# Final RMSNorm of the expert stage: scaling of output rows shared between the Scalar, GpSimd and Vector engines

A Trainium2 kernel in raw Bass, reviewed for correctness before it was run.

## The reference

~~~python
import math
import jax, jax.numpy as jnp
from jax import lax
import numpy as np
D_MODEL = 1024
BATCH = 1
SEQ = 1024
DEPTH = 1
D_MIX = D_MODEL
S5_WIDTH = D_MIX // 2
S5_GROUP = 16
S5_GROUPS = S5_WIDTH // S5_GROUP
S5_STATE = 64
S5_MAX_RE = -1e-4
DN_HEADS = 4
DN_HEAD_DIM = 128
DN_WIDTH = DN_HEADS * DN_HEAD_DIM
DN_CONV = 5
DN_CHUNK = 64
IN_COLS = S5_WIDTH + 4 * DN_WIDTH + 4 * DN_HEADS
N_EXPERT_GROUPS = 4
EXPERTS_PER_GROUP = 8
N_EXPERTS = N_EXPERT_GROUPS * EXPERTS_PER_GROUP
TOP_K = 2
D_EXPERT = 512
MOE_BLOCK = 128
NORM_EPS = 1e-6
kernel_name = 'hybrid_s5_gdn_hier_moe_encoder'
def _rmsnorm(x, w):
    xf = x.astype(jnp.float32)
    return xf * lax.rsqrt(jnp.mean(xf * xf, axis=-1, keepdims=True) + NORM_EPS) * w.astype(jnp.float32)
def _l2norm(x):
    return x * lax.rsqrt(jnp.sum(x * x, axis=-1, keepdims=True) + NORM_EPS)
def _ssm_combine(left, right):
    a_l, b_l = left
    a_r, b_r = right
    return a_r * a_l, a_r * b_l + b_r
def _s5_scan(u, lam_re, lam_im, log_dt, b_re, b_im, c_re, c_im, reverse):
    f32 = jnp.float32
    lam = lax.complex(jnp.minimum(lam_re.astype(f32), S5_MAX_RE), lam_im.astype(f32))
    dt = jnp.exp(log_dt.astype(f32))[:, None]
    lam_bar = jnp.exp(lam * dt)
    b_bar = ((lam_bar - 1.0) / lam)[:, :, None] * lax.complex(b_re.astype(f32), b_im.astype(f32))
    bu = jnp.einsum('blgp,gnp->blgn', u.astype(jnp.complex64), b_bar)
    a = jnp.broadcast_to(lam_bar, bu.shape)
    _, state = lax.associative_scan(_ssm_combine, (a, bu), reverse=reverse, axis=1)
    c = lax.complex(c_re.astype(f32), c_im.astype(f32))
    return jnp.real(jnp.einsum('blgn,gpn->blgp', state, c))
def _s5_mixer(u, lam_re, lam_im, log_dt, b_re, b_im, c_re, c_im, d, w_glu, b_glu):
    bsz, seq, _ = u.shape
    u = u.astype(jnp.float32)
    ug = u.reshape(bsz, seq, S5_GROUPS, S5_GROUP)
    y_f = _s5_scan(ug, lam_re[0], lam_im[0], log_dt[0], b_re[0], b_im[0], c_re[0], c_im[0], False)
    y_b = _s5_scan(ug, lam_re[1], lam_im[1], log_dt[1], b_re[1], b_im[1], c_re[1], c_im[1], True)
    y = (y_f + y_b).reshape(bsz, seq, S5_WIDTH) + d * u
    y = jax.nn.gelu(y, approximate=False)
    return y * jax.nn.sigmoid(y @ w_glu + b_glu)
def _centred_dwconv(x, w):
    ch = x.shape[-1]
    pad = DN_CONV // 2
    return lax.conv_general_dilated(x, w[:, None, :], window_strides=(1,), padding=((pad, pad),),
                                    dimension_numbers=('NWC', 'WIO', 'NWC'), feature_group_count=ch)
def _gated_delta_chunked(q, k, v, g, beta):
    bsz, nh, seq, dk = q.shape
    dv = v.shape[-1]
    n_chunks = seq // DN_CHUNK
    q, k, v = [t.reshape(bsz, nh, n_chunks, DN_CHUNK, -1) for t in (q, k, v)]
    g = jnp.cumsum(g.reshape(bsz, nh, n_chunks, DN_CHUNK), axis=-1)
    beta = beta.reshape(bsz, nh, n_chunks, DN_CHUNK)
    tril = jnp.tril(jnp.ones((DN_CHUNK, DN_CHUNK), bool))
    strict = jnp.tril(jnp.ones((DN_CHUNK, DN_CHUNK), bool), -1)
    diff = g[..., :, None] - g[..., None, :]
    decay = jnp.where(tril, jnp.exp(jnp.where(tril, diff, 0.0)), 0.0)
    kb = k * beta[..., None]
    a_mat = jnp.where(strict, jnp.einsum('bhnid,bhnjd->bhnij', kb, k) * decay, 0.0)
    sys = jnp.eye(DN_CHUNK, dtype=q.dtype) + a_mat
    rhs = jnp.concatenate([v * beta[..., None], kb * jnp.exp(g)[..., None]], axis=-1)
    sol = lax.linalg.triangular_solve(sys, rhs, left_side=True, lower=True, unit_diagonal=True)
    u_c, w_c = sol[..., :dv], sol[..., dv:]
    attn = jnp.where(tril, jnp.einsum('bhnid,bhnjd->bhnij', q, k) * decay, 0.0)
    g_last = g[..., -1]
    k_dec = k * jnp.exp(g_last[..., None] - g)[..., None]
    q_dec = q * jnp.exp(g)[..., None]
    def step(state, inp):
        q_i, k_i, u_i, w_i, attn_i, gl_i = inp
        v_new = u_i - jnp.einsum('bhck,bhkv->bhcv', w_i, state)
        o_i = jnp.einsum('bhck,bhkv->bhcv', q_i, state) + jnp.einsum('bhij,bhjv->bhiv', attn_i, v_new)
        state = state * jnp.exp(gl_i)[..., None, None] + jnp.einsum('bhck,bhcv->bhkv', k_i, v_new)
        return state, o_i
    xs = tuple(jnp.moveaxis(t, 2, 0) for t in (q_dec, k_dec, u_c, w_c, attn, g_last))
    s0 = jnp.zeros((bsz, nh, dk, dv), q.dtype)
    _, o = lax.scan(step, s0, xs)
    return jnp.moveaxis(o, 0, 2).reshape(bsz, nh, seq, dv)
def _gdn_mixer(qkv, z, a_raw, b_raw, conv_w, a_log, dt_bias, norm_w):
    f32 = jnp.float32
    bsz, seq, _ = qkv.shape
    qkv = jax.nn.silu(_centred_dwconv(qkv.astype(f32), conv_w.astype(f32)))
    q, k, v = jnp.split(qkv, 3, axis=-1)
    def heads(t):
        return t.reshape(bsz, seq, DN_HEADS, DN_HEAD_DIM).transpose(0, 2, 1, 3)
    q = _l2norm(heads(q)) * DN_HEAD_DIM ** -0.5
    k = _l2norm(heads(k))
    v = heads(v)
    g = -jnp.exp(a_log.astype(f32)) * jax.nn.softplus(a_raw.astype(f32) + dt_bias.astype(f32))
    beta = jax.nn.sigmoid(b_raw.astype(f32))
    g = g.transpose(0, 2, 3, 1)
    beta = beta.transpose(0, 2, 3, 1)
    def flip(t):
        return jnp.flip(t, axis=2)
    o_f = _gated_delta_chunked(q, k, v, g[:, 0], beta[:, 0])
    o_b = flip(_gated_delta_chunked(flip(q), flip(k), flip(v), flip(g[:, 1]), flip(beta[:, 1])))
    o = (o_f + o_b).transpose(0, 2, 1, 3)
    zh = z.astype(f32).reshape(bsz, seq, DN_HEADS, DN_HEAD_DIM)
    o = o * lax.rsqrt(jnp.mean(o * o, axis=-1, keepdims=True) + NORM_EPS) * norm_w.astype(f32) * jax.nn.silu(zh)
    return o.reshape(bsz, seq, DN_WIDTH)
def _hier_moe(h, w_rg, b_rg, w_re, b_re, w_gate, w_up, w_down):
    n_tok, d = h.shape
    g_logits = h @ w_rg + b_rg
    g_prob = jax.nn.softmax(g_logits.astype(jnp.float32), axis=-1)
    _, g_sel = lax.top_k(g_logits, 1)
    p_group = jnp.take_along_axis(g_prob, g_sel, axis=-1)
    e_logits_all = jnp.einsum('td,gde->tge', h, w_re) + b_re
    e_logits = jnp.take_along_axis(e_logits_all, g_sel[:, :, None], axis=1)[:, 0]
    top_val, top_idx = lax.top_k(e_logits, TOP_K)
    gate = jax.nn.softmax(top_val.astype(jnp.float32), axis=-1) * p_group
    expert_idx = (g_sel * EXPERTS_PER_GROUP + top_idx).astype(jnp.int32)
    n_assign = n_tok * TOP_K
    n_blocks = -(-n_assign // MOE_BLOCK) + N_EXPERTS
    n_slots = n_blocks * MOE_BLOCK
    flat_e = expert_idx.reshape(-1)
    flat_tok = jnp.repeat(jnp.arange(n_tok, dtype=jnp.int32), TOP_K)
    flat_w = gate.reshape(-1)
    order = jnp.argsort(flat_e)
    e_sorted, tok_sorted, w_sorted = flat_e[order], flat_tok[order], flat_w[order]
    counts = jnp.bincount(flat_e, length=N_EXPERTS)
    padded = ((counts + MOE_BLOCK - 1) // MOE_BLOCK) * MOE_BLOCK
    pad_end = jnp.cumsum(padded)
    pad_start = pad_end - padded
    start = jnp.cumsum(counts) - counts
    dest = pad_start[e_sorted] + (jnp.arange(n_assign, dtype=jnp.int32) - start[e_sorted])
    slot_tok = jnp.zeros((n_slots,), jnp.int32).at[dest].set(tok_sorted)
    slot_w = jnp.zeros((n_slots,), jnp.float32).at[dest].set(w_sorted)
    block_start = jnp.arange(n_blocks, dtype=jnp.int32) * MOE_BLOCK
    block_expert = jnp.minimum(jnp.searchsorted(pad_end, block_start, side='right'), N_EXPERTS - 1)
    x_blocks = h[slot_tok].reshape(n_blocks, MOE_BLOCK, d)
    def expert_block(args):
        xb, e = args
        hid = jax.nn.silu(xb @ w_gate[e]) * (xb @ w_up[e])
        return hid @ w_down[e]
    y = lax.map(expert_block, (x_blocks, block_expert)).reshape(n_slots, d)
    return jnp.zeros((n_tok, d), y.dtype).at[slot_tok].add(y * slot_w[:, None])
def setup_inputs(seed: int = 0) -> dict:
    key = jax.random.key(seed)
    ks = jax.random.split(key, 32)
    f32 = jnp.float32
    def nrm(k, shape, s):
        return jax.random.normal(k, shape, f32) * s
    st = (DEPTH, 2, S5_GROUPS, S5_STATE)
    dt_gdn = jnp.exp(jax.random.uniform(ks[15], (DEPTH, 2, DN_HEADS), f32, math.log(1e-3), math.log(1e-1)))
    return {
        'x': nrm(ks[0], (BATCH, SEQ, D_MODEL), 1.0),
        'norm_mix': 1.0 + nrm(ks[1], (DEPTH, D_MODEL), 0.02),
        'w_in': nrm(ks[2], (DEPTH, D_MODEL, IN_COLS), D_MODEL ** -0.5),
        's5_lam_re': -0.5 + nrm(ks[3], st, 0.01),
        's5_lam_im': math.pi * jnp.arange(S5_STATE, dtype=f32) + nrm(ks[4], st, 0.01),
        's5_log_dt': jax.random.uniform(ks[5], (DEPTH, 2, S5_GROUPS), f32, math.log(1e-3), math.log(1e-1)),
        's5_b_re': nrm(ks[6], (DEPTH, 2, S5_GROUPS, S5_STATE, S5_GROUP), (2 * S5_GROUP) ** -0.5),
        's5_b_im': nrm(ks[7], (DEPTH, 2, S5_GROUPS, S5_STATE, S5_GROUP), (2 * S5_GROUP) ** -0.5),
        's5_c_re': nrm(ks[8], (DEPTH, 2, S5_GROUPS, S5_GROUP, S5_STATE), S5_STATE ** -0.5),
        's5_c_im': nrm(ks[9], (DEPTH, 2, S5_GROUPS, S5_GROUP, S5_STATE), S5_STATE ** -0.5),
        's5_d': nrm(ks[10], (DEPTH, S5_WIDTH), 1.0),
        's5_w_glu': nrm(ks[11], (DEPTH, S5_WIDTH, S5_WIDTH), S5_WIDTH ** -0.5),
        's5_b_glu': nrm(ks[12], (DEPTH, S5_WIDTH), 0.01),
        'gdn_conv_w': nrm(ks[13], (DEPTH, DN_CONV, 3 * DN_WIDTH), DN_CONV ** -0.5),
        'gdn_a_log': jnp.log(jax.random.uniform(ks[14], (DEPTH, 2, DN_HEADS), f32, 1.0, 16.0)),
        'gdn_dt_bias': dt_gdn + jnp.log(-jnp.expm1(-dt_gdn)),
        'gdn_norm_w': 1.0 + nrm(ks[16], (DEPTH, DN_HEAD_DIM), 0.02),
        'w_out': nrm(ks[17], (DEPTH, D_MIX, D_MODEL), D_MIX ** -0.5),
        'norm_ffn': 1.0 + nrm(ks[18], (DEPTH, D_MODEL), 0.02),
        'router_w_group': nrm(ks[19], (DEPTH, D_MODEL, N_EXPERT_GROUPS), D_MODEL ** -0.5),
        'router_b_group': nrm(ks[20], (DEPTH, N_EXPERT_GROUPS), 0.01),
        'router_w_expert': nrm(ks[21], (DEPTH, N_EXPERT_GROUPS, D_MODEL, EXPERTS_PER_GROUP), D_MODEL ** -0.5),
        'router_b_expert': nrm(ks[22], (DEPTH, N_EXPERT_GROUPS, EXPERTS_PER_GROUP), 0.01),
        'expert_w_gate': nrm(ks[23], (DEPTH, N_EXPERTS, D_MODEL, D_EXPERT), D_MODEL ** -0.5),
        'expert_w_up': nrm(ks[24], (DEPTH, N_EXPERTS, D_MODEL, D_EXPERT), D_MODEL ** -0.5),
        'expert_w_down': nrm(ks[25], (DEPTH, N_EXPERTS, D_EXPERT, D_MODEL), D_EXPERT ** -0.5),
        'norm_final': 1.0 + nrm(ks[26], (D_MODEL,), 0.02),
    }
def reference(x, norm_mix, w_in, s5_lam_re, s5_lam_im, s5_log_dt, s5_b_re, s5_b_im, s5_c_re, s5_c_im,
              s5_d, s5_w_glu, s5_b_glu, gdn_conv_w, gdn_a_log, gdn_dt_bias, gdn_norm_w, w_out, norm_ffn,
              router_w_group, router_b_group, router_w_expert, router_b_expert,
              expert_w_gate, expert_w_up, expert_w_down, norm_final):
    x = x.astype(jnp.float32)
    bsz, seq, d = x.shape
    cuts = [S5_WIDTH, S5_WIDTH + 3 * DN_WIDTH, S5_WIDTH + 4 * DN_WIDTH, S5_WIDTH + 4 * DN_WIDTH + 2 * DN_HEADS]
    for i in range(DEPTH):
        h = _rmsnorm(x, norm_mix[i])
        proj = h @ w_in[i]
        u_s5, qkv, z, a_raw, b_raw = jnp.split(proj, cuts, axis=-1)
        y_s5 = _s5_mixer(u_s5, s5_lam_re[i], s5_lam_im[i], s5_log_dt[i], s5_b_re[i], s5_b_im[i],
                         s5_c_re[i], s5_c_im[i], s5_d[i], s5_w_glu[i], s5_b_glu[i])
        y_dn = _gdn_mixer(qkv, z, a_raw.reshape(bsz, seq, 2, DN_HEADS), b_raw.reshape(bsz, seq, 2, DN_HEADS),
                          gdn_conv_w[i], gdn_a_log[i], gdn_dt_bias[i], gdn_norm_w[i])
        x = x + jnp.concatenate([y_s5, y_dn], axis=-1) @ w_out[i]
        h = _rmsnorm(x, norm_ffn[i]).reshape(bsz * seq, d)
        y = _hier_moe(h, router_w_group[i], router_b_group[i], router_w_expert[i], router_b_expert[i],
                      expert_w_gate[i], expert_w_up[i], expert_w_down[i])
        x = x + y.reshape(bsz, seq, d)
    return _rmsnorm(x, norm_final)
_drawn_inputs = setup_inputs
def setup_inputs(seed=0):
    import zlib
    import numpy as np
    out = dict(_drawn_inputs(seed))
    spreads = {}
    factors = {'s5_lam_re': 200.0,
     's5_b_glu': 50.311,
     'gdn_norm_w': 2.944,
     'router_b_group': 21.38,
     'router_b_expert': 12.147,
     'norm_final': 22.061,
     's5_lam_im': 38.912,
     's5_log_dt': 36.544,
     's5_b_re': 49.784,
     's5_b_im': 49.912,
     's5_c_re': 46.064,
     's5_c_im': 50.976,
     'norm_ffn': 3.438}
    for name, (base, spread) in spreads.items():
        noise = np.random.default_rng([zlib.crc32(name.encode()), seed]).standard_normal(out[name].shape)
        drawn = base * np.exp(spread * noise) if base else spread * noise
        out[name] = __import__('jax').numpy.asarray(drawn.astype(out[name].dtype))
    for name, factor in factors.items():
        out[name] = (out[name] * factor).astype(out[name].dtype)
    return out
~~~

## The kernel before

This version passed the check below.

Parts that the change does not touch are left out, as marked.

~~~python
from contextlib import ExitStack, contextmanager
import math
import concourse.bass as bass
from concourse import mybir
F32 = mybir.dt.float32
F32R = mybir.dt.float32r
I32 = mybir.dt.int32
U32 = mybir.dt.uint32
ALU = mybir.AluOpType
ACT = mybir.ActivationFunctionType
AX = mybir.AxisListType
P = 128
D = 1024
L = 1024
KT = D // P
TT = L // P
H = 4
DH = 128
DW = H * DH
S5W = 512
NG = 32
GC = 16
NS = 64
# ... lines 24 to 26 left out
IN_COLS = 2576
EPS = 1e-6
NEXP = 32
NGRP = 4
EPG = 8
DE = 512
MAXB = L * 2 // P + NEXP - 1
TWO_PI = 2.0 * math.pi
MAGIC = 1.5 * 2.0 ** 23
BIG = 1.0e30
# ... lines 37 to 45 left out
class Core:
# ... lines 47 to 49 left out
    def sb(self, name, shape, dt=F32, side="left"):
        return self.stack.enter_context(self.nc.sbuf_tensor(name, shape, dt, side=side))
    def ps(self, name, shape, dt=F32):
        return self.stack.enter_context(self.nc.psum_tensor(name, shape, dt))
    def sem(self, name):
        self.sems.append(self.nc.alloc_semaphore(name))
# ... lines 56 to 98 left out
def in_projection(nc, core, c, a, out, tb, y_dram, filled, s5_dram, g_dram, z_dram):
# ... lines 100 to 131 left out
    S = {n: core.sem("pj_" + n) for n in names}
# ... lines 133 to 140 left out
    NJ = 12
    ZC = 528
    ZH = ZC // 2
    CONV = 2 * KT
# ... lines 145 to 173 left out
    with nc.Block() as block:
# ... lines 175 to 458 left out
        def _(dve):
# ... lines 460 to 472 left out
            for half in range(2):
# ... lines 474 to 479 left out
                for t in range(4 * half, 4 * half + 4):
                    dve.tensor_scalar(xs[:, t, :], xs[:, t, :], ms[:, t:t + 1], None, ALU.mult).then_inc(S["x_h"], 1)
            lo_rows(0)
            for n in range(3):
# ... lines 484 to 515 left out
            for j in range(NJ):
# ... lines 517 to 553 left out
                for i in scaled_in.get(j, ()):
                    dve.wait_ge(S["rows_out"], i + 1)
                    scale = nrs[:, i // 4, i % 4, :].rearrange("p (t o) -> p t o", o=1).broadcast_to([P, TT, P])
                    dve.tensor_tensor(head_rows(i), head_rows(i), scale, ALU.mult).then_inc(S["scaled"], 1)
def scratch(nc, name, shape, dt=F32, side="left"):
    with ExitStack() as s:
# ... lines 560 to 576 left out
class gates:
# ... lines 578 to 624 left out
    def softplus(self, act):
# ... lines 626 to 628 left out
        act.wait_ge(s, 1)
        act.activation(t2[:], t2[:], ACT.Exp, scale=-1.0).then_inc(s, 1)
        act.wait_ge(s, 2)
        act.activation(t2[:], t2[:], ACT.Ln, bias=1.0).then_inc(s, 1)
        act.activation(par[:, 1, :], par[:, 1, :], ACT.Exp).then_inc(s, 1)
        act.activation(self.tb["beta"][:], self.xb, ACT.Sigmoid).then_inc(s, 1)
    def factors(self, act):
# ... lines 636 to 667 left out
def delta_net(nc, core, c, a, out, tb, o_sum, a_dram, x_dram, g_dram, s5_dram, x1, tab_ld):
# ... lines 669 to 675 left out
    NB = 2 * H * 8
# ... lines 677 to 682 left out
    X = [core.ps(f"bank_x{d}", [P, H, P]) for d in range(2)]
    Y = [core.ps(f"bank_y{d}", [P, H, P]) for d in range(2)]
    V = [core.ps(f"bank_v{d}", [P, H, P]) for d in range(2)]
    O = [core.ps(f"bank_o{d}", [P, H, P]) for d in range(2)]
    names = ("kk kq absd decay masked amat attn alev t16 tt16 z zc dd tt t tt6 ks r solved vn vdec vb qs o_part "
             "av kv o o_added state a_out blk_ld tc_ld t_out").split()
    S = {n: [core.sem(f"dn_{n}{d}") for d in range(2)] for n in names}
# ... lines 690 to 704 left out
    HALF = (slice(0, 64), slice(64, 128))
# ... lines 706 to 713 left out
    with nc.Block() as block:
        @block.sync
        def _(sp):
# ... lines 717 to 759 left out
            for t in range(TT):
# ... lines 761 to 768 left out
                if t == 3:
                    for j in range(S5_EARLY):
                        sp.dma_start(s5_early(x1)[j], s5_dram[j]).then_inc(tab_ld[j], 16)
        @block.tensor
        def _(pe):
# ... lines 774 to 941 left out
        def _(act):
# ... lines 943 to 945 left out
            for name, t, d in delta_schedule():
                b, up = t % 2, early(d)
                if name == "decay":
# ... lines 949 to 953 left out
                    wait("absd", d, t + 1)
                    act.activation(e_b[d][:, b], e_b[d][:, b], ACT.Exp, scale=-1.0).then_inc(S["decay"][d], 1)
                elif name in ("z4", "z5"):
                    n = 3 * t + (1 if name == "z4" else 2)
# ... lines 958 to 1032 left out
COOKED = (("B", 2 * 2 * NP5 * GC), ("C", 2 * 2 * NP5 * GC), ("pw", 2 * (T5 + 1) * 2 * NP5),
          ("npi", (T5 + 1) * 2 * NP5), ("tau", 2 * NP5))
COOKED_COLS = sum(n for _, n in COOKED)
# ... lines 1036 to 1045 left out
class s5_discretised:
    def __init__(self, core, c, a, space, results, rho, banks):
        DJ = 2 * NP5
# ... lines 1049 to 1055 left out
        BC = take(2 * DJ * GC + 8 * P)
# ... lines 1057 to 1067 left out
    N_LD = 2 + 1 + 2 + 16
    RE, DTC, AR, TH, TN, EM, EE, SN, SH, DR, DI, MM, T1, T2, QR, QI, TAU = range(17)
    def loads(self, eng):
# ... lines 1071 to 1076 left out
        for i, n in enumerate(("s5_c_re", "s5_c_im")):
            for d in range(2):
                for half in range(2):
                    src = a[n][0, d].rearrange("(h j a) p n -> h a j p n", h=2, a=2)[half]
                    for x in range(2):
                        dst = self.Cn[:, 4 * i + 2 * d + half, NS * x:NS * x + NS]
                        eng.dma_start(dst, src[x]).then_inc(ld, 16)
    def turn(self, pe):
        DJ, ident = 2 * NP5, self.c["ident"]
        pe.wait_ge(self.ld, 16 * self.N_LD)
# ... lines 1087 to 1093 left out
    def act_part(self, act, part):
# ... lines 1095 to 1101 left out
        elif part == 1:
            act.wait_ge(self.made["ar"], 1)
            act.activation(s[:, self.TN], s[:, self.AR], ACT.Tanh, scale=0.5).then_inc(self.acts, 1)
        elif part == 2:
            act.wait_ge(self.made["theta"], 1)
            act.activation(s[:, self.SN], s[:, self.TH], ACT.Sin).then_inc(self.acts, 1)
            act.activation(s[:, self.SH], s[:, self.TH], ACT.Sin, scale=0.5).then_inc(self.acts, 1)
        elif part == 3:
            C = s5_cooked(self.cooked)["C"]
# ... lines 1111 to 1225 left out
class s5_tables:
    HJ = NP5 // 2
# ... lines 1228 to 1283 left out
    def store(self, pool):
        S = self.S
# ... lines 1286 to 1315 left out
    def turn_E(self, pe, u):
        S = self.S
# ... lines 1318 to 1332 left out
    def multiply(self, pe, u):
        S = self.S
# ... lines 1335 to 1345 left out
    def E_out(self, act, u):
        S = self.S
        for n in range(4 * u, 4 * u + 4):
            slot, turn = n % len(self.stage), n // len(self.stage)
            act.wait_ge(S["turned"], n + 1)
            if turn:
                act.wait_ge(self.e_st[slot], 16 * turn)
            act.activation(self.stage[slot], self.banks[n % 4], ACT.Copy).then_inc(S["turned_out"], 1)
    def u_out(self, act, m):
        S = self.S
# ... lines 1356 to 1375 left out
    def twiddle(self, act, u):
        S = self.S
        sn, cs = self.a_pair(u)
        act.wait_ge(S["angles"], u + 1)
        act.activation(cs, sn, ACT.Abs).then_inc(S["twiddled"], 1)
        act.activation(self.negated(u), sn, ACT.Sin, scale=-6.283185).then_inc(S["twiddled"], 1)
        act.wait_ge(S["twiddled"], 4 * u + 2)
        act.activation(sn, sn, ACT.Sin, scale=6.283185).then_inc(S["twiddled"], 1)
        act.activation(cs, cs, ACT.Sin, scale=-6.283185, bias=self.half_pi[:, 0:1]).then_inc(S["twiddled"], 1)
    def kernel(self, act, u):
        S = self.S
        KK = self.KK[u // 2]
# ... lines 1388 to 1404 left out
    def begin(self, dve):
        S = self.S
# ... lines 1407 to 1433 left out
    def angles(self, dve, u):
        S = self.S
# ... lines 1436 to 1448 left out
    def make_BD(self, dve, u):
        S = self.S
# ... lines 1451 to 1459 left out
    def make_G(self, dve, u):
        S = self.S
# ... lines 1462 to 1489 left out
    def kernel_middle(self, dve, hf):
        S, KK = self.S, self.KK[hf]
# ... lines 1492 to 1499 left out
S5_EARLY = 3
def s5_early(x1):
    free = x1[:].rearrange("p t n -> p (t n)")
    return [free[:, S5_COLS * n:S5_COLS * (n + 1)] for n in range(S5_EARLY)]
def s5_ring(tab, x1):
    return s5_early(x1) + [tab[:, n, :] for n in range(S5_RING - S5_EARLY)]
def load_s5_row(sp, S_ld, ring, s5_dram, j):
    sp.dma_start(ring[j % S5_RING], s5_dram[j]).then_inc(S_ld[j % S5_RING], 16)
def s5_and_projection(nc, core, c, a, s5_dram, ring, tab_ld, rho, yT, x1, wo, wo_hi, wo_lo, o_sum, after_sum, z_dram, ydn,
                      logits, h_dram, filled):
    NR = NGRP + NEXP
# ... lines 1511 to 1543 left out
    S = {n: core.sem("s5m_" + n) for n in names}
    names = "w_ld x_ld w_hi y_hi w_lo y_lo par mm x1 sq ms rt rs h turned hT lg store0 store1".split()
    Q = {n: core.sem("op_" + n) for n in names}
# ... lines 1547 to 1549 left out
    PIECES = [(k, half) for first in (4, 0) for k in range(first, first + 4) for half in range(2)]
# ... lines 1551 to 1562 left out
    with nc.Block() as block:
        @block.sync
        def _(sp):
# ... lines 1566 to 1578 left out
            for t in range(4, TT):
                sp.wait_ge(S["gated"], H * (t - 3))
                sp.dma_start(zr[:, t % 4, :], z_dram[t]).then_inc(z_ld[t % 4], 16)
            sp.dma_start(x1[:], a["x"].rearrange("b (t p) d -> p (b t) d", p=P)).then_inc(Q["x_ld"], 16)
            with nc.allow_non_contiguous_dma(reason="small parameters"):
                sp.dma_start(wr[:, :, 0:NGRP], a["router_w_group"][0].rearrange("(k p) n -> p k n", p=P)
                             ).then_inc(Q["par"], 16)
                for g in range(NGRP):
                    sp.dma_start(wr[:, :, NGRP + EPG * g:NGRP + EPG * (g + 1)],
                                 a["router_w_expert"][0, g].rearrange("(k p) n -> p k n", p=P)
                                 ).then_inc(Q["par"], 16)
                sp.dma_start(br[:, 0:NGRP], a["router_b_group"].partition_broadcast(P)).then_inc(Q["par"], 16)
                sp.dma_start(br[:, NGRP:], a["router_b_expert"].rearrange("o g e -> o (g e)")
                             .partition_broadcast(P)).then_inc(Q["par"], 16)
            sp.wait_ge(S["gated_turned"], TT)
            sp.dma_start(nf, a["norm_ffn"].partition_broadcast(P)).then_inc(Q["par"], 16)
            for t in range(TT):
                sp.wait_ge(Q["h"], t + 1)
# ... lines 1597 to 1601 left out
        def _(pe):
# ... lines 1603 to 1653 left out
            def project(t):
                if t < 2:
                    pe.wait_ge(S["gate"], t + 3)
                else:
                    pe.wait_ge(Q["x1"], t - 1)
                for n, (k, half) in enumerate(PIECES):
                    if n % 8 == 0:
# ... lines 1661 to 1681 left out
            def logit(t):
                pe.wait_ge(Q["par"], 16 * 8)
                pe.wait_ge(Q["hT"], 2 * t + 2)
                for k in range(KT):
# ... lines 1686 to 1722 left out
        def _(dve):
# ... lines 1724 to 1754 left out
            dve.wait_ge(S["roots"], 1)
            dve.reciprocal(rs[:], rt[:]).then_inc(S["means"], 1)
            dve.wait_ge(S["means"], 2)
            for t in range(TT):
# ... lines 1759 to 1773 left out
            for t in range(TT):
                dve.wait_ge(Q["mm"], t + 1)
                dve.tensor_tensor(x1[:, t, :], x1[:, t, :], mm_ps[:, t % 2].rearrange("p a n -> p (a n)"), ALU.add
                                  ).then_inc(Q["x1"], 1)
                dve.wait_ge(Q["sq"], t + 1)
                dve.tensor_scalar(stats["ms"][:, t:t + 1], stats["ss"][:, t:t + 1], 1.0 / D, EPS, ALU.mult, ALU.add
                                  ).then_inc(Q["ms"], 1)
                dve.wait_ge(Q["rt"], t + 1)
                dve.reciprocal(stats["rs"][:, t:t + 1], stats["rt"][:, t:t + 1]).then_inc(Q["rs"], 1)
                dve.wait_ge(Q["rs"], t + 1)
                dve.wait_ge(Q["par"], 16 * 8)
                if t >= 2:
                    dve.wait_ge(store[t % 2], 16 * (t // 2))
# ... lines 1787 to 1790 left out
            dve.tensor_tensor(logits[:], lg_ps[:, 0:TT * NR].rearrange("p (t n) -> p t n", n=NR),
                              br[:].rearrange("p (o n) -> p o n", o=1).broadcast_to([P, TT, NR]), ALU.add
                              ).then_inc(Q["x1"], 1)
        @block.gpsimd
        def _(pool):
# ... lines 1796 to 1823 left out
        def _(act):
# ... lines 1825 to 1830 left out
            def gated_out(t):
                act.wait_ge(S["gated_turned"], t + 1)
                act.activation(ydn[:, :, t * P:(t + 1) * P], gps[:, t % 2, :].rearrange("p (h n) -> p h n", h=H),
                               ACT.Copy, scale=nw[:, 0:1]).then_inc(S["gated_out"], 1)
            def sigmoid(m):
                act.wait_ge(S["glu"], m + 1)
# ... lines 1837 to 1859 left out
            for j in range(NP5):
                if j >= 2:
                    act.wait_ge(S["scan"], j - 1)
                for d in range(2):
                    act.activation(decay[:, j % 2, d], starts[:], ACT.Copy,
                                   scale=rho[:, NP5 * d + j:NP5 * d + j + 1]).then_inc(S["decay"], 1)
                for n in (2 * j, 2 * j + 1):
                    t, h = n // H, n % H
# ... lines 1868 to 1906 left out
            for t in range(TT):
                act.wait_ge(Q["x1"], t + 1)
                if t:
                    act.wait_ge(Q["sq"], t)
                act.activation(sq, x1[:, t, :], ACT.Square, accum_out=stats["ss"][:, t:t + 1]).then_inc(Q["sq"], 1)
                act.wait_ge(Q["ms"], t + 1)
                act.activation(stats["rt"][:, t:t + 1], stats["ms"][:, t:t + 1], ACT.Sqrt).then_inc(Q["rt"], 1)
                if t + 2 < TT:
                    for part in (1, 0):
# ... lines 1916 to 1927 left out
def router(nc, core, c, a, logits, rt, wg, wu, early):
    NB = MAXB + 2
# ... lines 1930 to 1955 left out
    GMAX, GSUM, M1, M2, W, TMP = range(6)
    def last(x, n):
        return x.rearrange("p (t o) -> p t o", o=1).broadcast_to([P, x.shape[1], n])
    def tiles(x, n=TT):
# ... lines 1960 to 2076 left out
                                  ALU.is_equal).then_inc(hit, 1)
            dve.wait_ge(m, 3)
            step(dve.tensor_copy(rt["slot_tok"][:, 0:NB], ps[:, 2, 0:NB]))
            step(dve.tensor_copy(rt["count"][:], blocks[:, 1, NEXP - 1:NEXP]))
            step(dve.tensor_scalar(ebf[:], ps[:, 3, P:P + NB], float(NEXP - 1), None, ALU.min))
            seq(lambda: dve.tensor_copy(rt["block"][:], ebf[:]))
def experts(nc, core, c, a, rt, h_dram, y_dram, wg, wu, early, x1, out):
    KD = DE // P
    wd = core.sb("w_down", [P, KD, D])
    idx = core.sb("gather_idx", [P, 2], I32)
    xg = core.sb("gathered", [P, 2, D])
    xT_hi, xT_lo = core.sb("gathered_T_hi", [P, KT, P], F32R), core.sb("gathered_T_lo", [P, KT, P], F32R)
    sg = core.sb("silu_gate", [P, DE])
    hid = core.sb("hidden", [P, DE])
    RING = 4
    PIECE = KT * DE // 2
    hi = core.sb("w_hi", [P, RING, PIECE], F32R)
    at_end = scratch(nc, "at_end", [P, RING * PIECE])
    lo = core.sb("w_lo", [P, RING, PIECE], F32R)
    hT_hi, hT_lo = core.sb("hidden_T_hi", [P, KD, P], F32R), core.sb("hidden_T_lo", [P, KD, P], F32R)
    y = core.sb("expert_out", [P, 2, D])
    gu_ps = core.ps("gate_up_mm", [P, 2, 512])
    g_ps, u_ps = gu_ps[:, 0], gu_ps[:, 1]
    x_ps = core.ps("x_turned", [P, 2, 512])
    h_ps = core.ps("h_turned_ps", [P, 512])
    y_ps = core.ps("down_mm", [P, 2, 512])
    names = ("piece_hi piece_lo piece_mm gate_mm up_mm x_turned xT_hi xT_lo silu hid h_turned hT_hi hT_lo down_mm "
             "y_out idx turn iota small picks picked_mm picked last sum par add sq ms rt rs res").split()
    S = {n: core.sem("ex_" + n) for n in names}
    ld = [core.sem(f"ex_ld{j}") for j in range(6)]
    gathered = [core.sem(f"ex_gathered{s}") for s in range(2)]
    stored = [core.sem(f"ex_stored{s}") for s in range(2)]
    w_gate = a["expert_w_gate"].rearrange("o e (p k) n -> p (o e) k n", k=KT)
    w_up = a["expert_w_up"].rearrange("o e (p k) n -> p (o e) k n", k=KT)
    w_down = a["expert_w_down"].rearrange("o e (p k) n -> p (o e) k n", k=KD)
    y_blocks = y_dram.rearrange("(b p) d -> b p d", p=P)
    PAIRS = (MAXB + 1) // 2
    iota = core.sb("ex_iota", [P, P])
    picks = core.sb("picks_turned", [P, TT, 2, P])
    pick = core.sb("pick", [P, TT, P])
    y_last = core.sb("last_rows", [P, D])
    base = core.sb("last_base", [P, 2])
    place = core.sb("place", [P, 2, TT])
    dest_f = core.sb("dest_f", [P, 2, TT])
    gate_f = core.sb("gate_before_last", [P, 2, TT])
    dest = core.sb("dest_before_last", [P, 2, TT], I32)
    st = core.sb("cb_stats", [P, 4, TT])
    res = at_end[:, 0:2 * D].rearrange("p (s n) -> p s n", s=2)
    sq, nf = at_end[:, 2 * D:3 * D], at_end[:, 3 * D:4 * D]
    got = [[core.sem(f"ex_got{t}{k}") for k in range(2)] for t in range(TT)]
    out_stored = [core.sem(f"ex_out_stored{s}") for s in range(2)]
    out_rows = out.rearrange("b (t p) d -> p (b t) d", p=P)
    sum_ps = (gu_ps, x_ps, y_ps)
    free = [wg, wg, wu, wu, wd, wd]
    def row_buffer(t, k):
        if t == 6:
            return xg[:, k, :]
        n = 2 * (t % 7 % 2) + k
        return free[t % 7][:].rearrange("p k n -> p (k n)")[:, n * D:(n + 1) * D]
    def raw(j):
        w, half = ((wg, wu, wd)[j // 2], j % 2)
        n = (KD if j >= 4 else KT) // 2
        return w[:, half * n:half * n + n, :]
    def flat(j):
        return raw(j).rearrange("p k n -> p (k n)")
    def slot(s, j):
        return (6 * s + j) % RING
    @contextmanager
    def pairs(eng, count):
        with eng.Fori(0, PAIRS // 6) as q:
            with eng.If(q * 12 < count):
                with eng.Fori(0, 6) as r:
                    yield q * 6 + r
    def odd_and_even(i):
        return ((i * 2 + 1, 1), (i * 2 + 2, 0))
    with nc.Block() as block:
        @block.sync
        def _(sp):
            count = sp.value_load(rt["count"][0:1, 0:1], min_val=16, max_val=MAXB)
            def expert(b):
                return sp.value_load(rt["block"][0:1, bass.ds(b, 1)], min_val=0, max_val=NEXP - 1)
# ... lines 2158 to 2171 left out
            with pairs(sp, count) as i:
                for b, s in odd_and_even(i):
# ... lines 2174 to 2178 left out
                    with sp.If(b < count + 1):
                        e = expert(b - 1)
                        for j in (4, 5):
                            sp.wait_ge(S["piece_lo"], b * 6 + (j - 5))
                            load(j, e)
            sp.wait_ge(S["piece_mm"], count * 6 + 6)
            sp.dma_start(nf, a["norm_final"].rearrange("(o n) -> o n", o=1).partition_broadcast(P)
                         ).then_inc(S["par"], 16)
            for t in range(TT):
                sp.wait_ge(S["res"], t + 1)
                sp.dma_start(out_rows[:, t, :], res[:, t % 2, :]).then_inc(out_stored[t % 2], 16)
            for n in range(2):
                sp.wait_ge(out_stored[n], 16 * TT // 2)
        @block.gpsimd
        def _(pool):
            count = pool.value_load(rt["count"][0:1, 0:1], min_val=16, max_val=MAXB)
            def gather(s, b, wait_idx):
                pool.tensor_copy(idx[:, s:s + 1], rt["slot_tok"][:, bass.ds(b, 1)]).then_inc(S["idx"], 1)
                pool.wait_ge(S["idx"], wait_idx)
                pool.sem_inc(S["turn"], 1)
                pool.indirect_dma_start(out=xg[:, s, :], out_offset=None, in_=h_dram,
                                        in_offset=bass.IndirectOffsetOnAxis(ap=idx[:, s:s + 1], axis=0)
                                        ).then_inc(gathered[s], 16)
            gather(0, 0, 1)
            pool.iota(iota[:], [[1, P]], base=0, channel_multiplier=0, allow_small_or_imprecise_dtypes=True
                      ).then_inc(S["iota"], 1)
            with pairs(pool, count) as i:
                for s in range(2):
                    b = i * 2 + s
                    with pool.If(b < count):
                        pool.wait_ge(S["x_turned"], b + 1)
                        gather(1 - s, b + 1, b + 2)
            pool.wait_ge(gathered[0], 16 * (count // 2 + 1))
            pool.wait_ge(gathered[1], 16 * ((count + 1) // 2))
            pool.sem_inc(S["turn"], 1)
            pool.wait_ge(stored[0], 16 * (count // 2) + 16)
            pool.wait_ge(stored[1], 16 * ((count + 1) // 2))
            pool.wait_ge(S["piece_lo"], count * 6 + 6)
            pool.wait_ge(S["x_turned"], count + 1)
            pool.sem_inc(S["turn"], 1)
            pool.wait_ge(S["small"], 8)
            for t in range(TT):
                if t == 7:
                    pool.wait_ge(S["add"], 2)
                for k in range(2):
                    pool.indirect_dma_start(out=row_buffer(t, k), out_offset=None, in_=y_dram,
                                            in_offset=bass.IndirectOffsetOnAxis(ap=dest[:, k, t:t + 1], axis=0)
                                            ).then_inc(got[t][k], 16)
        @block.tensor
        def _(pe):
            count = pe.value_load(rt["count"][0:1, 0:1], min_val=16, max_val=MAXB)
            def turn_rows(s):
                for k in range(KT):
                    mm = pe.transpose(x_ps[:, k // 4, (k % 4) * P:(k % 4 + 1) * P], xg[:, s, k:D:KT],
                                      c["ident"][:])
                mm.then_inc(S["x_turned"], 1)
            def times_rows(dst, s, j, lo_count, mark):
                pe.wait_ge(S["piece_lo"], lo_count)
                at = slot(s, j)
                for x in range(KT // 2):
                    k = (j % 2) * (KT // 2) + x
                    cols = slice(x * DE, x * DE + DE)
                    pe.matmul(dst, xT_hi[:, k, :], hi[:, at, cols], start=k == 0, stop=False)
                    pe.matmul(dst, xT_hi[:, k, :], lo[:, at, cols], start=False, stop=False)
                    mm = pe.matmul(dst, xT_lo[:, k, :], hi[:, at, cols], start=False, stop=k == KT - 1)
                mm.then_inc(S["piece_mm"], 1)
                if mark:
                    pe.sem_inc(S[mark], 1)
            def turn_hidden(b):
                pe.wait_ge(S["hid"], b)
                for k in range(KD):
                    mm = pe.transpose(h_ps[:, k * P:(k + 1) * P], hid[:, k:DE:KD], c["ident"][:])
                mm.then_inc(S["h_turned"], 1)
            def turn_picks():
                pe.wait_ge(S["picks"], 2 * TT)
                for t in range(TT):
                    for k in range(2):
                        mm = pe.matmul(x_ps[:, t // 4, (t % 4) * P:(t % 4 + 1) * P], picks[:, t, k, :], c["ident"][:],
                                       start=k == 0, stop=k == 1)
                mm.then_inc(S["picked_mm"], 1)
            def times_down(b, s):
                pe.wait_ge(S["hT_lo"], b)
                pe.wait_ge(S["y_out"], b)
                for j in (4, 5):
                    pe.wait_ge(S["piece_lo"], b * 6 + (j + 1))
                    at = slot(s, j)
                    for x in range(KD // 2):
                        k = (j - 4) * (KD // 2) + x
                        for half in range(2):
# ... lines 2268 to 2271 left out
                            mm = pe.matmul(dst, hT_lo[:, k, :], hi[:, at, cols], start=False, stop=k == KD - 1)
                    mm.then_inc(S["piece_mm"], 1)
            pe.wait_ge(gathered[0], 16)
            turn_rows(0)
            pe.wait_ge(S["xT_lo"], 1)
            for j in range(4):
                times_rows((g_ps, u_ps)[j // 2], 0, j, j + 1, None)
            pe.wait_ge(S["piece_mm"], 4)
            pe.sem_inc(S["piece_mm"], 2)
            pe.wait_ge(gathered[1], 16)
            turn_rows(1)
            with pairs(pe, count) as i:
                for b, s in odd_and_even(i):
# ... lines 2285 to 2295 left out
                    with pe.If(b == count):
                        pe.wait_ge(S["piece_mm"], b * 6)
                        pe.sem_inc(S["piece_mm"], 4)
                        turn_hidden(b)
# ... lines 2300 to 2302 left out
            for t in range(TT):
# ... lines 2304 to 2306 left out
                elif t == 1:
                    pe.wait_ge(S["picked"], 1)
                elif t == 2:
                    pe.wait_ge(S["last"], 1)
                else:
                    pe.wait_ge(S["add"], 2 * (t - 3) + 1)
# ... lines 2313 to 2315 left out
                if t == 0:
                    pe.wait_ge(S["picked"], 1)
                    pe.wait_ge(S["last"], 1)
                for half in range(2):
                    mm = pe.matmul(dst[:, half, :], pick[:, t, :], y_last[:, half * 512:half * 512 + 512],
                                   start=False, stop=True)
                mm.then_inc(S["sum"], 1)
        @block.scalar
        def _(act):
# ... lines 2325 to 2328 left out
            def rows_out(b):
                act.wait_ge(S["x_turned"], b + 1)
                act.activation(xT_hi[:].rearrange("p k n -> p (k n)"), x_ps[:].rearrange("p a n -> p (a n)"),
                               ACT.Copy).then_inc(S["xT_hi"], 1)
            def split(s, j, loaded, mm_count):
                act.wait_ge(ld[j], loaded)
                if mm_count is not None:
                    act.wait_ge(S["piece_mm"], mm_count)
                act.activation(hi[:, slot(s, j), :], flat(j), ACT.Copy).then_inc(S["piece_hi"], 1)
            def silu(mm_count):
                act.wait_ge(S["piece_mm"], mm_count)
                act.activation(sg[:], g_ps, ACT.Silu).then_inc(S["silu"], 1)
            for j in range(4):
# ... lines 2342 to 2351 left out
            with pairs(act, count) as i:
                for b, s in odd_and_even(i):
# ... lines 2354 to 2371 left out
                        act.wait_ge(S["piece_hi"], b * 6 + 6)
                        act.sem_inc(S["piece_hi"], 4)
                        for j in (4, 5):
                            split(1 - s, j, b * 16 + 16, b * 6 + (j - 1))
                    with act.If(b == count):
                        act.wait_ge(S["picked_mm"], 1)
                        act.activation(pick[:].rearrange("p t n -> p (t n)"), x_ps[:].rearrange("p a n -> p (a n)"),
                                       ACT.Copy).then_inc(S["picked"], 1)
                        act.wait_ge(S["piece_mm"], b * 6 + 6)
                        act.activation(y_last[:], y_ps[:].rearrange("p a n -> p (a n)"), ACT.Copy
                                       ).then_inc(S["last"], 1)
                    with act.If(b < count):
                        act.wait_ge(S["piece_mm"], b * 6 + 6)
                        act.wait_ge(stored[1 - s], i * 16 + 16)
                        act.activation(y[:, 1 - s, :], y_ps[:].rearrange("p a n -> p (a n)"), ACT.Copy
                                       ).then_inc(S["y_out"], 1)
                        act.wait_ge(S["y_out"], b + 1)
                        act.dma_start(y_blocks[bass.ds(b - 1, 1)].rearrange("o p d -> p (o d)"), y[:, 1 - s, :]
                                      ).then_inc(stored[1 - s], 16)
            act.activation(sg[:, 0:1], c["ones"][:, 0:1], ACT.Sqrt)
            for t in range(TT):
                act.wait_ge(S["add"], 2 * (t + 1))
                if t:
                    act.wait_ge(S["sq"], t)
                act.activation(sq, x1[:, t, :], ACT.Square, accum_out=st[:, 0, t:t + 1]).then_inc(S["sq"], 1)
                act.wait_ge(S["ms"], t + 1)
                act.activation(st[:, 2, t:t + 1], st[:, 1, t:t + 1], ACT.Sqrt).then_inc(S["rt"], 1)
        @block.vector
        def _(dve):
            count = dve.value_load(rt["count"][0:1, 0:1], min_val=16, max_val=MAXB)
            def rest(s, j, n):
                dve.wait_ge(S["piece_hi"], n)
                at = slot(s, j)
                dve.tensor_tensor(lo[:, at, :], flat(j), hi[:, at, :].bitcast(F32), ALU.subtract
                                  ).then_inc(S["piece_lo"], 1)
            def rows_rest(b):
                dve.wait_ge(S["xT_hi"], b + 1)
                dve.tensor_tensor(xT_lo[:].rearrange("p k n -> p (k n)"), x_ps[:].rearrange("p a n -> p (a n)"),
                                  xT_hi[:].rearrange("p k n -> p (k n)").bitcast(F32), ALU.subtract
                                  ).then_inc(S["xT_lo"], 1)
            def hidden(b, mm_count):
                dve.wait_ge(S["piece_mm"], mm_count)
                dve.wait_ge(S["silu"], b + 1)
                dve.tensor_tensor(hid[:], sg[:], u_ps, ALU.mult).then_inc(S["hid"], 1)
            def places():
                small = Steps(dve, S["small"])
                small(dve.tensor_copy(base[:, 0:1], rt["count"][:]))
                small(dve.tensor_copy(dest_f[:], rt["dest"][:]))
                small.done()
                small(dve.tensor_scalar(base[:, 1:2], base[:, 0:1], float(P), float(P), ALU.mult, ALU.subtract))
                small.done()
                small(dve.tensor_scalar(place[:], dest_f[:], base[:, 1:2], None, ALU.subtract))
                small.done()
                small(dve.tensor_scalar(gate_f[:], place[:], 0.0, None, ALU.is_lt))
                small(dve.tensor_scalar(dest_f[:], place[:], -1.0, base[:, 1:2], ALU.min, ALU.add))
                small.done()
                small(dve.tensor_tensor(gate_f[:], gate_f[:], rt["gate"][:], ALU.mult))
                small(dve.tensor_copy(dest[:], dest_f[:]))
                dve.wait_ge(S["iota"], 1)
                for t in range(TT):
                    for k in range(2):
                        dve.tensor_scalar(picks[:, t, k, :], iota[:], place[:, k, t:t + 1], rt["gate"][:, k, t:t + 1],
                                          ALU.is_equal, ALU.mult).then_inc(S["picks"], 1)
            for j in range(3):
                rest(0, j, j + 1)
# ... lines 2437 to 2450 left out
                        for j in (4, 5):
                            rest(s, j, b * 6 + (j + 1))
                    with dve.If(b < count + 1):
                        dve.wait_ge(S["hT_hi"], b)
                        dve.tensor_tensor(hT_lo[:].rearrange("p k n -> p (k n)"), h_ps[:],
                                          hT_hi[:].rearrange("p k n -> p (k n)").bitcast(F32), ALU.subtract
                                          ).then_inc(S["hT_lo"], 1)
                    with dve.If(b + 1 < count):
                        rest(1 - s, 0, b * 6 + 7)
                        rest(1 - s, 1, b * 6 + 8)
                    with dve.If(b < count):
                        hidden(b, b * 6 + 4)
                        rows_rest(b + 1)
                    with dve.If(b + 1 < count):
                        rest(1 - s, 2, b * 6 + 9)
                        rest(1 - s, 3, b * 6 + 10)
                    with dve.If(b + 1 == count):
                        dve.wait_ge(S["piece_lo"], b * 6 + 6)
                        dve.sem_inc(S["piece_lo"], 4)
                        for j in (4, 5):
                            rest(1 - s, j, b * 6 + (j + 7))
            def norm(t):
                dve.wait_ge(S["sq"], t + 1)
                dve.tensor_scalar(st[:, 1, t:t + 1], st[:, 0, t:t + 1], 1.0 / D, EPS, ALU.mult, ALU.add
                                  ).then_inc(S["ms"], 1)
                dve.wait_ge(S["rt"], t + 1)
                dve.reciprocal(st[:, 3, t:t + 1], st[:, 2, t:t + 1]).then_inc(S["rs"], 1)
                dve.wait_ge(S["rs"], t + 1)
                if t >= 2:
                    dve.wait_ge(out_stored[t % 2], 16 * (t // 2))
                dve.scalar_tensor_tensor(out=res[:, t % 2, :], in0=x1[:, t, :], scalar=st[:, 3, t:t + 1],
                                         in1=nf, op0=ALU.mult, op1=ALU.mult).then_inc(S["res"], 1)
            dve.wait_ge(S["small"], 8)
            dve.wait_ge(S["par"], 16)
            for t in range(TT):
                dve.wait_ge(S["sum"], t + 1)
                dve.wait_ge(got[t][0], 16)
                dve.scalar_tensor_tensor(out=x1[:, t, :], in0=row_buffer(t, 0), scalar=gate_f[:, 0, t:t + 1],
                                         in1=sum_ps[t % 3][:].rearrange("p a n -> p (a n)"),
                                         op0=ALU.mult, op1=ALU.add).then_inc(S["add"], 1)
                dve.wait_ge(got[t][1], 16)
                dve.wait_ge(S["add"], 2 * t + 1)
                dve.scalar_tensor_tensor(out=x1[:, t, :], in0=row_buffer(t, 1), scalar=gate_f[:, 1, t:t + 1],
                                         in1=x1[:, t, :], op0=ALU.mult, op1=ALU.add).then_inc(S["add"], 1)
                if t:
                    norm(t - 1)
            norm(TT - 1)
def hybrid_encoder(nc, a, out):
    h_dram = nc.dram_tensor("h_rows", [L, D], F32).ap()
    s5_dram = nc.dram_tensor("s5_rows_dram", [NP5, P, S5_COLS], F32).ap()
    z_dram = nc.dram_tensor("silu_z_dram", [TT, P, DW], F32).ap()
    g_dram = nc.dram_tensor("gate_sums", [2, TT, 2 * H, P], F32).ap()
    a_dram = nc.dram_tensor("delta_blocks", [TT, 2, P * H * P + P], F32).ap()
    x_dram = nc.dram_tensor("delta_inverses", [TT, 2, 2, 8 * H, 256], F32).ap()
    y_dram = nc.dram_tensor("expert_rows_dram", [(MAXB + 1) * P, D], F32).ap()
    with ExitStack() as whole:
        core = Core(nc, whole)
        c = constants(core)
        filled = core.sem("expert_rows_filled")
        with ExitStack() as late:
            lc = Core(nc, late)
# ... lines 2512 to 2550 left out
_INS = ["x", "norm_mix", "w_in", "s5_lam_re", "s5_lam_im", "s5_log_dt", "s5_b_re", "s5_b_im", "s5_c_re", "s5_c_im",
# ... lines 2552 to 2554 left out
def kernel(**inputs):
# ... lines 2556 to 2560 left out
    for name in _INS:
        arr = np.ascontiguousarray(inputs[name])
        arrays[f"in_{name}"] = arr
        aps[name] = nc.dram_tensor(f"in_{name}", arr.shape, mybir.dt.from_np(arr.dtype), kind="ExternalInput").ap()
    out = nc.dram_tensor("out", (1, L, D), F32, kind="ExternalOutput").ap()
# ... lines 2566 to 2569 left out
~~~

## The change

The change takes most of the final normalisation off the Vector engine at the tail of `experts`. For the first six of the eight row tiles, the Scalar engine multiplies `x1` by the reciprocal root into `res`. The GpSimd engine then multiplies that tile in place by the `norm_final` weights. The Vector engine keeps the fused `scalar_tensor_tensor` for the last two tiles, so that the kernel does not end on the slower two-engine path.

~~~diff
--- before.py
+++ after.py
@@ -2100,9 +2100,9 @@
     x_ps = core.ps("x_turned", [P, 2, 512])
     h_ps = core.ps("h_turned_ps", [P, 512])
     y_ps = core.ps("down_mm", [P, 2, 512])
     names = ("piece_hi piece_lo piece_mm gate_mm up_mm x_turned xT_hi xT_lo silu hid h_turned hT_hi hT_lo down_mm "
-             "y_out idx turn iota small picks picked_mm picked last sum par add sq ms rt rs res").split()
+             "y_out idx turn iota small picks picked_mm picked last sum par add sq ms rt rs scaled res").split()
     S = {n: core.sem("ex_" + n) for n in names}
     ld = [core.sem(f"ex_ld{j}") for j in range(6)]
     gathered = [core.sem(f"ex_gathered{s}") for s in range(2)]
     stored = [core.sem(f"ex_stored{s}") for s in range(2)]
@@ -2126,8 +2126,9 @@
     got = [[core.sem(f"ex_got{t}{k}") for k in range(2)] for t in range(TT)]
     out_stored = [core.sem(f"ex_out_stored{s}") for s in range(2)]
     out_rows = out.rearrange("b (t p) d -> p (b t) d", p=P)
     sum_ps = (gu_ps, x_ps, y_ps)
+    POOL_ROWS = TT - 2
     free = [wg, wg, wu, wu, wd, wd]
     def row_buffer(t, k):
         if t == 6:
             return xg[:, k, :]
@@ -2223,8 +2224,12 @@
                 for k in range(2):
                     pool.indirect_dma_start(out=row_buffer(t, k), out_offset=None, in_=y_dram,
                                             in_offset=bass.IndirectOffsetOnAxis(ap=dest[:, k, t:t + 1], axis=0)
                                             ).then_inc(got[t][k], 16)
+            pool.wait_ge(S["par"], 16)
+            for t in range(POOL_ROWS):
+                pool.wait_ge(S["scaled"], t + 1)
+                pool.tensor_tensor(res[:, t % 2, :], res[:, t % 2, :], nf, ALU.mult).then_inc(S["res"], 1)
         @block.tensor
         def _(pe):
             count = pe.value_load(rt["count"][0:1, 0:1], min_val=16, max_val=MAXB)
             def turn_rows(s):
@@ -2395,8 +2400,15 @@
                     act.wait_ge(S["sq"], t)
                 act.activation(sq, x1[:, t, :], ACT.Square, accum_out=st[:, 0, t:t + 1]).then_inc(S["sq"], 1)
                 act.wait_ge(S["ms"], t + 1)
                 act.activation(st[:, 2, t:t + 1], st[:, 1, t:t + 1], ACT.Sqrt).then_inc(S["rt"], 1)
+                if t < POOL_ROWS:
+                    act.wait_ge(S["rs"], t + 1)
+                    act.wait_ge(S["piece_mm"], count * 6 + 6)
+                    if t >= 2:
+                        act.wait_ge(out_stored[t % 2], 16 * (t // 2))
+                    act.activation(res[:, t % 2, :], x1[:, t, :], ACT.Copy, scale=st[:, 3, t:t + 1]
+                                   ).then_inc(S["scaled"], 1)
         @block.vector
         def _(dve):
             count = dve.value_load(rt["count"][0:1, 0:1], min_val=16, max_val=MAXB)
             def rest(s, j, n):
@@ -2474,15 +2486,16 @@
                 dve.tensor_scalar(st[:, 1, t:t + 1], st[:, 0, t:t + 1], 1.0 / D, EPS, ALU.mult, ALU.add
                                   ).then_inc(S["ms"], 1)
                 dve.wait_ge(S["rt"], t + 1)
                 dve.reciprocal(st[:, 3, t:t + 1], st[:, 2, t:t + 1]).then_inc(S["rs"], 1)
+                if t < POOL_ROWS:
+                    return
                 dve.wait_ge(S["rs"], t + 1)
-                if t >= 2:
-                    dve.wait_ge(out_stored[t % 2], 16 * (t // 2))
+                dve.wait_ge(S["par"], 16)
+                dve.wait_ge(out_stored[t % 2], 16 * (t // 2))
                 dve.scalar_tensor_tensor(out=res[:, t % 2, :], in0=x1[:, t, :], scalar=st[:, 3, t:t + 1],
                                          in1=nf, op0=ALU.mult, op1=ALU.mult).then_inc(S["res"], 1)
             dve.wait_ge(S["small"], 8)
-            dve.wait_ge(S["par"], 16)
             for t in range(TT):
                 dve.wait_ge(S["sum"], t + 1)
                 dve.wait_ge(got[t][0], 16)
                 dve.scalar_tensor_tensor(out=x1[:, t, :], in0=row_buffer(t, 0), scalar=gate_f[:, 0, t:t + 1],
~~~

## The check

The check is the build for the chip, then a run in the instruction-level simulator with its race detector on. The run must end, and the outputs must be finite and agree with the reference within bounds. The ways it can end:

A. it passes
B. a data race: two accesses to the same memory (SBUF, PSUM or DRAM) that nothing orders, a PSUM bank conflict among them
C. a semaphore race: a wait that different increments can meet, or an increment or clear that is not ordered with a wait and can change what the wait sees
D. deadlock or hang: instructions wait on each other for ever, whether the build finds the cycle, the simulator stops, or the run times out
E. NaN or inf turns up in an output or on the way
F. wrong values: finite, but they differ from the reference by more than the check allows
G. a read of memory that was never written or still holds another tile's data, or an access out of bounds
H. the build refuses the kernel: no space, an operand or instruction that the hardware rules do not allow, or a check of the builder such as low-precision accumulation
I. the chip stops the program with an error

## The review, before the run

**Semaphore `res`, the place that deserves the least trust.** Before the change only DVE incremented it. Now two engines do: Pool for t = 0..5 (`pool.tensor_tensor(res[:, t % 2, :], ...).then_inc(S["res"], 1)`) and DVE for t = 6 and 7. SP reads it as an ordered count: `sp.wait_ge(S["res"], t + 1)`, then stores `res[:, t % 2, :]`. That is sound only if the increment for tile 6 cannot precede the increment for tile 5.

What holds back DVE in `norm(6)`:
- `sq` at least 7 and `rt` at least 7. Both come from ACT, which has passed its tile-5 Copy (`scaled` = 6) but never waits for Pool to consume it.
- `rs`, which is DVE's own, and `par`.
- `dve.wait_ge(out_stored[t % 2], 16 * (t // 2))`, that is `out_stored[0]` at least 48. This covers stores 0, 2 and 4. Store 4 needs `res` at least 5, hence Pool tiles 0..4.

None of these depends on Pool's tile 5, which writes `res[:, 1]`. Its store is counted on `out_stored[1]`, and DVE waits for that only in `norm(7)`. With `res` at 5, the sixth increment may therefore be Pool's tile 5 or DVE's tile 6. SP's `wait_ge(res, 6)` can be met by either. If DVE's comes first, SP stores slot 1 while Pool is still multiplying it.

Typical timing favours Pool. By the Trainium skill's GPSIMD Engine Reference, a two-input fp32 op of 2048 elements takes about 4.5 us, so about 2.2 us for 1024. DVE needs the completion of store 4 plus its own pass of over 1 us. The values would probably come out right, but a time margin is not an ordering, and the race detector is on.

**Slots of `res`.** ACT writes tile t after `out_stored[t % 2]` reaches 16·(t // 2): 16 for t = 2, 3 and 32 for t = 4, 5. Pool follows through `scaled`, which only ACT increments. DVE writes slot 0 after 48 and slot 1 after 48. Slot reuse is safe, and two stores in flight never share one `out_stored` semaphore.

**Overlay.** `at_end` is scratch taken just before `w_lo` is allocated, so `res` and `nf` appear to lie over `lo`. ACT's new `wait_ge(S["piece_mm"], count * 6 + 6)` is the condition SP uses before loading `nf`. It covers PE's last reads of `lo`, and DVE's writes through `piece_lo`. Safe.

**`nf`.** Pool waits for `par` at 16, and so does DVE for tiles 6 and 7. The `par` wait removed before the DVE loop guarded only reads of `nf`; the adds touch `x1`, row buffers and PSUM. Safe.

**`x1` and `st`.** ACT's Copy follows `add` at 2(t+1) and `rs` at t+1. DVE does not rewrite that tile of `x1` or that column of `st`. Safe.

**Deadlock.** Pool issues all sixteen gathers before its first multiply; the gathers for t = 7 need only `add` at least 2. ACT tile 2 waits for store 0, which needs Pool 0 and ACT 0. DVE tile 6 waits for store 4, which needs Pool 4 and ACT 4. Both of these store edges point to an earlier tile. DVE's early `return` still increments `rs`. There is no cycle.

**Counts.** `scaled` gets 6 and is waited to 6. `res` gets 6 + 2 = 8 and is waited to 8. Each `out_stored` ends at 64. The totals are right; only the order of the last three `res` increments is open.

**Legality and numerics.** Copy with a `[P, 1]` scale is used elsewhere in the kernel. Pool's operands are fp32 in SBUF, with equal shapes, and touch no PSUM. (x·rs)·w keeps the old order of products. One more semaphore is unlikely to exhaust the supply.

Chances: A 11%, B 7%, C 76%, D 2%, E 0.5%, F 1.5%, G 0.5%, H 1%, I 0.5%.

Forecast: C

## The result

The version failed with a semaphore race.

~~~text
SemaphoreRace: DVE (I-10630) increments semaphore 133:ex_res from 6 to 7 and is not ordered after SP (I-9175)'s wait for it >= 6, which can be met by Pool (I-9356) (incremented it to 6) and also by this update: on hardware the wait may pass after either.
~~~

## The repair

A later version passed the same check. Against the failing version:

~~~diff
--- before.py
+++ after.py
@@ -2095,19 +2095,19 @@
     lo = core.sb("w_lo", [P, RING, PIECE], F32R)
     hT_hi, hT_lo = core.sb("hidden_T_hi", [P, KD, P], F32R), core.sb("hidden_T_lo", [P, KD, P], F32R)
     y = core.sb("expert_out", [P, 2, D])
     gu_ps = core.ps("gate_up_mm", [P, 2, 512])
     g_ps, u_ps = gu_ps[:, 0], gu_ps[:, 1]
     x_ps = core.ps("x_turned", [P, 2, 512])
     h_ps = core.ps("h_turned_ps", [P, 512])
     y_ps = core.ps("down_mm", [P, 2, 512])
     names = ("piece_hi piece_lo piece_mm gate_mm up_mm x_turned xT_hi xT_lo silu hid h_turned hT_hi hT_lo down_mm "
-             "y_out idx turn iota small picks picked_mm picked last sum par add sq ms rt rs scaled res").split()
+             "y_out idx turn iota small picks picked_mm picked last sum par add sq ms rt rs scaled res res_pool").split()
     S = {n: core.sem("ex_" + n) for n in names}
     ld = [core.sem(f"ex_ld{j}") for j in range(6)]
     gathered = [core.sem(f"ex_gathered{s}") for s in range(2)]
     stored = [core.sem(f"ex_stored{s}") for s in range(2)]
     w_gate = a["expert_w_gate"].rearrange("o e (p k) n -> p (o e) k n", k=KT)
     w_up = a["expert_w_up"].rearrange("o e (p k) n -> p (o e) k n", k=KT)
     w_down = a["expert_w_down"].rearrange("o e (p k) n -> p (o e) k n", k=KD)
     y_blocks = y_dram.rearrange("(b p) d -> b p d", p=P)
     PAIRS = (MAXB + 1) // 2
@@ -2180,19 +2180,22 @@
                     with sp.If(b < count + 1):
                         e = expert(b - 1)
                         for j in (4, 5):
                             sp.wait_ge(S["piece_lo"], b * 6 + (j - 5))
                             load(j, e)
             sp.wait_ge(S["piece_mm"], count * 6 + 6)
             sp.dma_start(nf, a["norm_final"].rearrange("(o n) -> o n", o=1).partition_broadcast(P)
                          ).then_inc(S["par"], 16)
             for t in range(TT):
-                sp.wait_ge(S["res"], t + 1)
+                if t < POOL_ROWS:
+                    sp.wait_ge(S["res_pool"], t + 1)
+                else:
+                    sp.wait_ge(S["res"], t + 1 - POOL_ROWS)
                 sp.dma_start(out_rows[:, t, :], res[:, t % 2, :]).then_inc(out_stored[t % 2], 16)
             for n in range(2):
                 sp.wait_ge(out_stored[n], 16 * TT // 2)
         @block.gpsimd
         def _(pool):
             count = pool.value_load(rt["count"][0:1, 0:1], min_val=16, max_val=MAXB)
             def gather(s, b, wait_idx):
                 pool.tensor_copy(idx[:, s:s + 1], rt["slot_tok"][:, bass.ds(b, 1)]).then_inc(S["idx"], 1)
                 pool.wait_ge(S["idx"], wait_idx)
@@ -2222,19 +2225,19 @@
                 if t == 7:
                     pool.wait_ge(S["add"], 2)
                 for k in range(2):
                     pool.indirect_dma_start(out=row_buffer(t, k), out_offset=None, in_=y_dram,
                                             in_offset=bass.IndirectOffsetOnAxis(ap=dest[:, k, t:t + 1], axis=0)
                                             ).then_inc(got[t][k], 16)
             pool.wait_ge(S["par"], 16)
             for t in range(POOL_ROWS):
                 pool.wait_ge(S["scaled"], t + 1)
-                pool.tensor_tensor(res[:, t % 2, :], res[:, t % 2, :], nf, ALU.mult).then_inc(S["res"], 1)
+                pool.tensor_tensor(res[:, t % 2, :], res[:, t % 2, :], nf, ALU.mult).then_inc(S["res_pool"], 1)
         @block.tensor
         def _(pe):
             count = pe.value_load(rt["count"][0:1, 0:1], min_val=16, max_val=MAXB)
             def turn_rows(s):
                 for k in range(KT):
                     mm = pe.transpose(x_ps[:, k // 4, (k % 4) * P:(k % 4 + 1) * P], xg[:, s, k:D:KT],
                                       c["ident"][:])
                 mm.then_inc(S["x_turned"], 1)
             def times_rows(dst, s, j, lo_count, mark):
~~~

## Which parts matter

Each of these was run through the same check:

- only the part of the repair at lines 2104 to 2104 (from `"y_out idx turn iota small picks picked_mm picked last sum par add sq `) of the failing version: failed with a semaphore race, as before
- the repair without its part at lines 2189 to 2189 (from `sp.wait_ge(S["res"], t + 1)`) of the failing version: deadlocked ("DeadlockException: Deadlock detected! / simulate(): machine quiescent with 12 timeline(s) still parked — deadlock: /   core 0 I-10251: parked on SemWait { wait: SyncWait { sync_type: semaphore, id: 161, ant_name: Some("ex_out_stored0"), wait_mode: sem_ge_imm, wait_value: Some(16), wait_reg: None }, receive_overhead_ns: 8 }")
- the repair without its part at lines 2231 to 2231 (from `pool.tensor_tensor(res[:, t % 2, :], res[:, t % 2, :], nf, ALU.mult).t`) of the failing version: deadlocked ("DeadlockException: Deadlock detected! / simulate(): machine quiescent with 12 timeline(s) still parked — deadlock: /   core 0 I-10251: parked on SemWait { wait: SyncWait { sync_type: semaphore, id: 161, ant_name: Some("ex_out_stored0"), wait_mode: sem_ge_imm, wait_value: Some(16), wait_reg: None }, receive_overhead_ns: 8 }")

## Why

**The fault.** Two engines raise `S["res"]`, and SP reads it as an ordered count of finished tiles.
- Pool raises it for t = 0..5: `pool.tensor_tensor(res[:, t % 2, :], res[:, t % 2, :], nf, ALU.mult).then_inc(S["res"], 1)`.
- DVE raises it for t = 6 and 7, at the end of `norm(t)`: `in1=nf, op0=ALU.mult, op1=ALU.mult).then_inc(S["res"], 1)`.
- SP does `sp.wait_ge(S["res"], t + 1)` and then stores `res[:, t % 2, :]`.

The count means "tile t is ready" only if DVE's tile 6 cannot increment before Pool's tile 5 has.

**What orders DVE's tile 6.** In `norm(6)`, DVE waits for:
- ACT's `sq` and `rt`, which follow ACT's own Copy of tile 5 but not Pool's multiply of it;
- its own `rs`, and `par`;
- `dve.wait_ge(out_stored[t % 2], 16 * (t // 2))`, which at t = 6 is `out_stored[0] >= 48`.

The last one covers stores 0, 2 and 4. Store 4 follows SP's wait for `res >= 5`, so Pool's tiles 0..4 are done. Pool's tile 5 lies in slot 1, and its store counts on `out_stored[1]`, which DVE reads only at t = 7.

**The tool's message.** With `res` at 5, two increments are unordered: Pool's tile 5 and DVE's tile 6. SP's wait at t = 5 asks for 6, and either increment can meet it. In the simulated run Pool's came first, so the message shows DVE going "from 6 to 7". The checker objects because that update is "not ordered after" SP's wait, so on hardware it could have been the one that met it.

**The repair.** It gives Pool a semaphore of its own. Pool raises `res_pool`; SP waits `sp.wait_ge(S["res_pool"], t + 1)` for t < 6 and `sp.wait_ge(S["res"], t + 1 - POOL_ROWS)`, that is 1 and 2, for tiles 6 and 7. Each count now has one incrementing engine, so only Pool's tile 5 can raise `res_pool` to 6. SP's program order puts the six Pool waits before the two DVE waits. This cures the fault: SP can no longer take DVE's tile 6 for Pool's tile 5.

**Which lines matter.** The new name alone changes nothing: that run raced as before. It is needed so that the other two lines can refer to `res_pool`; the repair without it was not run. The SP and Pool lines work only together:
- Without the SP part, SP at t = 0 waits for `res >= 1`, and only DVE's `norm(6)` would raise it.
- Without the Pool part, SP at t = 0 waits for `res_pool >= 1`, and nothing raises it.

In both runs store 0 is never issued. The printed waiter wants `ex_out_stored0` at 16, which in the code is ACT's Copy wait at t = 2. ACT's Square for tile 3 comes later in ACT's code and `norm(3)` waits for it, so DVE never reaches `norm(6)`, and all stop. No line of the repair is unrelated to the fault.

A DVE wait for `res >= 6` before tile 6 would also order the two increments without a new semaphore (not run).

**Not settled.** The runs do not show how often the bad order would occur.

## On a chip

It could do harm: the Trainium skill's architecture overview says the engines run their own instruction streams and synchronise only through semaphores, and in the code nothing stops DVE's tile 6 from meeting SP's wait for 6. SP could then store slot 1 of `res` before Pool has finished multiplying tile 5, which could leave parts of that tile in the output without the `norm_final` factor. The simulated run had the harmless order, and no chip run is shown.

## The review in hindsight

The forecast, C, was right, and for the reported cause. The deciding step was listing every wait in front of DVE's tile 6 and asking which of them depends on Pool's tile 5: "`out_stored[0]` at least 48. This covers stores 0, 2 and 4." It gave the same pair of increments and the same wait for 6 as the tool. It also declined to let the timing estimate close the question.

One flaw: under "Slots of `res`" it says "Slot reuse is safe" without condition. DVE's write of slot 1 at t = 7 waits for store 5 through `out_stored[1]`, and store 5 is issued on the very wait that can pass early. In the bad order store 5 can complete while Pool is still working on tile 5, and DVE's tile 7 could then write the slot at the same time (not run). The safety of slot 1 rested on the order of `res`, which the review had just shown to be open.

## What to carry to other kernels

When a change moves part of a loop's work to another engine, look at each semaphore that now has increments from both, and at the handover from one engine to the other. For a wait read as an ordered count, list what the second engine waits for before its first increment and check that it includes the first engine's last increment. With double-buffered slots, a wait on the slot's own reuse reaches two tiles back and says nothing of the tile just before. Here one semaphore for each incrementing engine removed the ambiguity, but the increments and the waits had to move together: moving either alone deadlocked.
